# A change to a kernel

A Trainium2 kernel in Tile. Each change is traced through the code before it is run; then its result is given, and at the end why.

## The inputs

From the reference program:

~~~python
D_MODEL = 2048
BATCH = 1
SEQ = 256
DEPTH = 1
ATTN_HEADS = 16
ATTN_HEAD_DIM = D_MODEL // ATTN_HEADS
ATTN_WIDTH = ATTN_HEADS * ATTN_HEAD_DIM
DILATED_PATTERNS = ((128, 1), (512, 4), (2048, 16))
ATTN_BLOCK = 128
SSM_EXPAND = 2
SSM_INNER = SSM_EXPAND * D_MODEL
SSM_HEAD_DIM = 64
SSM_HEADS = SSM_INNER // SSM_HEAD_DIM
SSM_GROUPS = 8
SSM_STATE = 128
SSM_CONV = 4
SSM_CHUNK = 128
SSM_CONV_DIM = SSM_INNER + 2 * SSM_GROUPS * SSM_STATE
RMS_EPS = 1e-6
IN_SIZES = (ATTN_WIDTH, ATTN_WIDTH, ATTN_WIDTH, ATTN_WIDTH,
            SSM_INNER, SSM_CONV_DIM, SSM_HEADS, D_MODEL, D_MODEL)
N_IN = 4 * ATTN_WIDTH + SSM_INNER + SSM_CONV_DIM + SSM_HEADS + 2 * D_MODEL
kernel_name = 'hybrid_dilated_attn_ssd_block'
_drawn_inputs = setup_inputs
def setup_inputs(seed: int = 0) -> dict:
    key = jax.random.key(seed)
    ks = jax.random.split(key, 16)
    f32 = jnp.float32
    def dense(k, fan_in, fan_out):
        return jax.random.normal(k, (DEPTH, fan_in, fan_out), f32) * fan_in ** -0.5
    def gain(k, n):
        return 1.0 + 0.02 * jax.random.normal(k, (DEPTH, n), f32)
    x = jax.random.normal(ks[0], (BATCH, SEQ, D_MODEL), f32)
    norm_w = gain(ks[1], D_MODEL)
    w_in = dense(ks[2], D_MODEL, N_IN)
    conv_w = jax.random.normal(ks[3], (DEPTH, SSM_CONV, SSM_CONV_DIM), f32) * SSM_CONV ** -0.5
    conv_b = 0.01 * jax.random.normal(ks[4], (DEPTH, SSM_CONV_DIM), f32)
    u = jax.random.uniform(ks[5], (DEPTH, SSM_HEADS), f32)
    dt0 = jnp.exp(u * (math.log(0.1) - math.log(0.001)) + math.log(0.001))
    dt_bias = dt0 + jnp.log(-jnp.expm1(-dt0))
    a_log = jnp.log(jax.random.uniform(ks[6], (DEPTH, SSM_HEADS), f32, 1.0, 16.0))
    d_skip = gain(ks[7], SSM_HEADS)
    ssm_norm_w = gain(ks[8], SSM_INNER)
    w_attn_branch = dense(ks[9], ATTN_WIDTH, D_MODEL)
    w_ssm_branch = dense(ks[10], SSM_INNER, D_MODEL)
    w_out = dense(ks[11], D_MODEL, D_MODEL)
    final_norm_w = 1.0 + 0.02 * jax.random.normal(ks[12], (D_MODEL,), f32)
    return {'x': x, 'norm_w': norm_w, 'w_in': w_in, 'conv_w': conv_w, 'conv_b': conv_b,
            'dt_bias': dt_bias, 'a_log': a_log, 'd_skip': d_skip, 'ssm_norm_w': ssm_norm_w,
            'w_attn_branch': w_attn_branch, 'w_ssm_branch': w_ssm_branch, 'w_out': w_out,
            'final_norm_w': final_norm_w}
def setup_inputs(seed=0):
    import zlib
    import numpy as np
    out = dict(_drawn_inputs(seed))
    spreads = {}
    factors = {'norm_w': 3.446,
     'conv_b': 27.121,
     'd_skip': 64.0,
     'ssm_norm_w': 28.607,
     'final_norm_w': 8.424}
    for name, (base, spread) in spreads.items():
        noise = np.random.default_rng([zlib.crc32(name.encode()), seed]).standard_normal(out[name].shape)
        drawn = base * np.exp(spread * noise) if base else spread * noise
        out[name] = jnp.asarray(drawn.astype(out[name].dtype))
    for name, factor in factors.items():
        out[name] = (out[name] * factor).astype(out[name].dtype)
    return out
~~~

## The kernel

This version passes the check below.

~~~python
from contextlib import ExitStack
import numpy as np
import concourse.bass as bass
import concourse.tile as tile
from concourse import mybir
from concourse._compat import with_exitstack
F32 = mybir.dt.float32
F32R = mybir.dt.float32r
AF = mybir.ActivationFunctionType
ALU = mybir.AluOpType
PSUM = bass.MemoryType.PSUM
P = 128
S = 256
D = 2048
NH = 16
INNER = 4096
GROUPS = 8
SH = 64
EPS = 1e-6
KT = D // P
UNIT = 1024
UK = 8
UB = 2
SCALE = float(P) ** -0.5
N_RAW = 6
DT_LAG, CB_LAG, GT_LAG, TURN_LAG, Y_LAG, S_LAG = 2, 2, 1, 2, 3, 2
NEG = -1.0e30
OFF_Q, OFF_K, OFF_V, OFF_ZA = 0, D, 2 * D, 3 * D
OFF_ZS = 4 * D
OFF_X = OFF_ZS + INNER
OFF_B = OFF_X + INNER
OFF_C = OFF_B + GROUPS * P
OFF_DT = OFF_C + GROUPS * P
OFF_GA = OFF_DT + SH
OFF_GS = OFF_GA + D
def weight_plan():
    plan = []
    def cols(tag, src, off, n_kt):
        plan.append((tag, "a", src, off, n_kt, P))
    for g in range(GROUPS):
        cols(("B", g), "w_in", OFF_B + g * P, KT)
        cols(("C", g), "w_in", OFF_C + g * P, KT)
        if g == 0:
            plan.append((("dt", 0), "a", "w_in", OFF_DT, KT, SH))
        for t in range(4 * g, 4 * g + 4):
            cols(("xs", t), "w_in", OFF_X + t * P, KT)
            cols(("zs", t), "w_in", OFF_ZS + t * P, KT)
            if t % 2:
                cols(("gs", t // 2), "w_in", OFF_GS + (t // 2) * P, KT)
    for c in range(4):
        plan.append((("v", c), "b", "w_in", OFF_V + c * 512, KT, 512))
    for d in range(16):
        cols(("ssm", d), "w_ssm_branch", d * P, 2 * KT)
    for h in range(NH):
        cols(("q", h), "w_in", OFF_Q + h * P, KT)
        cols(("k", h), "w_in", OFF_K + h * P, KT)
        cols(("za", h), "w_in", OFF_ZA + h * P, KT)
    for d in range(16):
        cols(("ga", d), "w_in", OFF_GA + d * P, KT)
    for d in range(16):
        cols(("attn", d), "w_attn_branch", d * P, KT)
    for c in range(4):
        plan.append((("out", c), "b", "w_out", c * 512, KT, 512))
    return plan
PLAN = weight_plan()
FIRST = {}
N_UNITS = 0
for _tag, _form, _src, _off, _nkt, _w in PLAN:
    FIRST[_tag] = N_UNITS
    N_UNITS += _nkt * _w // UNIT
def lay_weights(mats):
    out = np.empty((N_UNITS, P, UNIT), np.float32)
    for tag, form, src, off, n_kt, w in PLAN:
        m = mats[src][:, off : off + w]
        uk = UNIT // w
        n = n_kt // uk
        out[FIRST[tag] : FIRST[tag] + n] = m.reshape(n, uk, P, w).transpose(0, 2, 1, 3).reshape(n, P, UNIT)
    return out
N_PK = 16 + 4 * 48 + 48 + 32 + 32 + 2
def lay_params(norm_w, conv_w, conv_b, ssm_norm_w, d_skip, dt_bias, a_log):
    pk = np.zeros((P, N_PK), np.float32)
    pk[:, 0:16] = norm_w.reshape(16, P).T
    pk[:, 16:208] = conv_w.reshape(4, 48, P).transpose(2, 0, 1).reshape(P, 192)
    pk[:, 208:256] = conv_b.reshape(48, P).T
    pk[:, 256:288] = ssm_norm_w.reshape(32, P).T
    pk[:64, 288:320] = d_skip.reshape(32, 2)[:, 0][None, :]
    pk[64:, 288:320] = d_skip.reshape(32, 2)[:, 1][None, :]
    pk[:SH, 320] = dt_bias
    pk[:SH, 321] = a_log
    return pk
N_CST = 384 * 3 + 128 * 3
def constants():
    i = np.arange(P)[:, None]
    j2 = np.arange(S)[None, :]
    cst = np.zeros((P, N_CST), np.float32)
    dist = np.concatenate([i - np.arange(P)[None, :], i + P - j2], axis=1)
    m1 = (dist >= 0) & (dist <= 128)
    m2 = (dist >= 0) & (dist % 4 == 0)
    m3 = (dist >= 0) & (dist % 16 == 0)
    count = m1.astype(np.float32) + m2 + m3
    cst[:, 0:384] = np.where(count > 0, -dist, NEG)
    cst[:, 384:768] = count
    tri = (i <= np.arange(P)[None, :]).astype(np.float32)
    cst[:, 768:896] = tri
    cst[:, 896:1024] = 1.0
    cst[:, 1024:1152] = tri
    cst[:, 1152:1280] = np.eye(P)
    cst[:, 1280:1408] = 1.0
    cst[127, 1408:1536] = 1.0
    return cst
@with_exitstack
def hybrid_block(ctx: ExitStack, tc: tile.TileContext, wall, xt, x, pk_d, cst_d, fw_d, out):
    nc = tc.nc
    ve, ac, gp, pe = nc.vector, nc.scalar, nc.gpsimd, nc.tensor
    cpool = ctx.enter_context(tc.tile_pool(name="const", bufs=1))
    stream = ctx.enter_context(tc.tile_pool(name="stream", bufs=4))
    ev = ctx.enter_context(tc.tile_pool(name="ev", bufs=2))
    big = ctx.enter_context(tc.tile_pool(name="big", bufs=1))
    dram = ctx.enter_context(tc.tile_pool(name="dram", bufs=1, space=bass.MemoryType.DRAM))
    ps = ctx.enter_context(tc.tile_pool(name="ps", bufs=1, space=PSUM))
    XT = big.tile([P, KT, 2 * S], F32R, name="XT", tag="xm")
    pk = cpool.tile([P, N_PK], F32, name="pk", tag="pk")
    cst = cpool.tile([P, N_CST], F32, name="cst", tag="cst")
    dist_c, count_c = cst[:, 0:384], cst[:, 384:768]
    mask3 = cst[:, 768:1152]
    ident = cst[:, 1152:1280]
    ones = cst[:, 1280:1408]
    sel = cst[:, 1408:1536]
    nw, dsk = pk[:, 256:288], pk[:, 288:320]
    half = cpool.tile([P, 2], F32, name="half", tag="half")
    gp.memset(half, -0.5)
    def bank(tag, bufs, name):
        return ps.tile([P, 512], F32, name=name, tag=tag, bufs=bufs)
    loaded = {}
    def load(n):
        loaded[n] = stream.tile([P, UNIT], F32, name=f"w{n}", tag="w", bufs=5)
        nc.sync.dma_start(loaded[n], wall[n])
    def unit(n, shape):
        if n not in loaded:
            load(n)
        w = loaded.pop(n)
        h = stream.tile([P, UNIT], F32R, name=f"h{n}", tag="h", bufs=3)
        ac.activation(h, w, AF.Copy)
        l = stream.tile([P, UNIT], F32R, name=f"l{n}", tag="l", bufs=3)
        ve.tensor_tensor(l, w, h.bitcast(F32), ALU.subtract)
        k, m = shape
        return h.rearrange("p (k m) -> p k m", k=k), l.rearrange("p (k m) -> p k m", k=k)
    def split(src, hi, lo, scale=1.0):
        ac.activation(hi, src, AF.Copy, scale=scale)
        if isinstance(scale, float):
            ve.tensor_tensor(lo, src, hi.bitcast(F32), ALU.subtract)
        else:
            ve.scalar_tensor_tensor(lo, src, scale, hi.bitcast(F32), ALU.mult, ALU.subtract)
    now = [0]
    due = []
    def after(ticks, f):
        due.append((now[0] + ticks, f))
    def tick(final=False):
        now[0] += 1
        while True:
            ready = [d for d in due if final or d[0] <= now[0]]
            if not ready:
                break
            d = min(ready, key=lambda e: e[0])
            due.remove(d)
            d[1]()
    def gemm_a(tag, xs_of, n_kt=KT, width=P):
        tick()
        name = f"{tag[0]}{tag[1]}"
        acc = bank("g", 4, f"ps_{name}")
        first = FIRST[tag]
        uk = UNIT // width
        for u in range(n_kt // uk):
            h, l = unit(first + u, (uk, width))
            for kk in range(uk):
                kt = u * uk + kk
                m = xs_of(kt)
                pe.matmul(acc[:width], h[:, kk, :], m, start=(kt == 0), stop=False)
                pe.matmul(acc[:width, S:], l[:, kk, :], m[:, :S], start=False, stop=(kt == n_kt - 1))
        return acc
    raw_left = [N_RAW]
    def project(tag, width=P):
        raw = raw_left[0] > 0
        raw_left[0] -= 1
        src = yT[0] if raw else XT
        return gemm_a(tag, lambda kt: src[:, kt, :], width=width), raw
    def evac(acc, out_ap, name, scale=1.0, raw=False):
        lo = ev.tile([P, S], F32, name=f"lo_{name}", tag="lo", bufs=2)
        ac.activation(lo, acc[:, S:], AF.Copy, scale=scale)
        if scale == 1.0:
            ve.tensor_tensor(out_ap, acc[:, :S], lo, ALU.add)
        else:
            ve.scalar_tensor_tensor(out_ap, acc[:, :S], scale, lo, ALU.mult, ALU.add)
        if raw:
            ve.tensor_tensor(out_ap, out_ap, rx, ALU.mult)
    def half_silu(h, out_ap, name):
        th = ev.tile([P, S], F32, name=f"th_{name}", tag="th", bufs=2)
        ac.activation(th, h, AF.Tanh)
        ve.scalar_tensor_tensor(out_ap, th, 1.0, h, ALU.add, ALU.mult)
    def gate(acc, out_ap, name, raw=False):
        h = ev.tile([P, S], F32, name=f"gh_{name}", tag="eh", bufs=2)
        evac(acc, h, name, raw=raw)
        ac.activation(h, h, AF.Tanh, scale=0.5)
        ve.tensor_scalar(out_ap, h, 0.5, 0.5, ALU.mult, ALU.add)
    def gemm_b(tag, xt_tile):
        name = f"{tag[0]}{tag[1]}"
        accs = [bank("g", 4, f"ps_{name}_{i}") for i in range(2)]
        first = FIRST[tag]
        for u in range(KT // UB):
            h, l = unit(first + u, (UB, 512))
            for kk in range(UB):
                kt = u * UB + kk
                for i in range(2):
                    xh = xt_tile[:, kt, i * P : (i + 1) * P]
                    xl = xt_tile[:, kt, S + i * P : S + (i + 1) * P]
                    pe.matmul(accs[i], xh, h[:, kk, :], start=(kt == 0), stop=False)
                    pe.matmul(accs[i], xh, l[:, kk, :], start=False, stop=False)
                    pe.matmul(accs[i], xl, h[:, kk, :], start=False, stop=(kt == KT - 1))
        return accs
    def rsqrt_rows(sqs, n, name):
        tot = bank("m1", 2, f"tot_{name}")
        for i in range(2):
            for j, sq in enumerate(sqs):
                pe.matmul(
                    tot[:, 2 * i : 2 * i + 2], sq[:, i * P : (i + 1) * P], ones[:, 0:2],
                    start=(j == 0), stop=(j == len(sqs) - 1),
                )
        var = ev.tile([P, 2], F32, name=f"var_{name}", tag="var", bufs=1)
        ve.tensor_scalar(var, tot[:, 0:4:2], 1.0 / n, EPS, ALU.mult, ALU.add)
        r = ev.tile([P, 2], F32, name=f"r_{name}", tag="rr", bufs=1)
        gp.tensor_tensor(r, var, half, ALU.pow)
        diag = ev.tile([P, S], F32, name=f"diag_{name}", tag="eh", bufs=2)
        rb = bank("m2", 2, f"rb_{name}")
        for i in range(2):
            ve.tensor_scalar(diag[:, i * P : (i + 1) * P], ident, r[:, i : i + 1], None, ALU.mult)
            pe.matmul(rb[:, i * P : (i + 1) * P], ones, diag[:, i * P : (i + 1) * P], start=True, stop=True)
        return rb
    early = big.tile([P, 28, S], F32, name="early", tag="yo1")
    xr, dts = early[:, :KT, :], early[:SH, KT:, :]
    yT = [big.tile([P, KT, 2 * S], F32R, name="yT0", tag="yo0")]
    rx = cpool.tile([P, S], F32, name="rx", tag="rx")
    nc.sync.dma_start(pk[:, :KT], pk_d[:, :KT])
    for c in range(4):
        cs = slice(4 * c, 4 * c + 4)
        nc.sync.dma_start(xr[:, cs, :], xt[:, cs, :])
        if c < 2:
            load(c)
        for kt in range(4 * c, 4 * c + 4):
            split(xr[:, kt], yT[0][:, kt, :S], yT[0][:, kt, S:], scale=pk[:, kt : kt + 1])
    nc.sync.dma_start(cst, cst_d)
    nc.sync.dma_start(pk[:, KT:], pk_d[:, KT:])
    sg_s = big.tile([P, 16, S], F32, name="sg_s", tag="sgs")
    for c in range(4):
        cs = slice(4 * c, 4 * c + 4)
        gp.tensor_tensor(sg_s[:, cs], xr[:, cs], xr[:, cs], ALU.mult)
    rb = rsqrt_rows([sg_s[:, kt] for kt in range(KT)], D, "x")
    ve.tensor_copy(rx, rb[:, :S])
    cw = cpool.tile([P, 240], F32, name="cw", tag="cw")
    ve.tensor_scalar(cw, pk[:, 16:256], 0.5, None, ALU.mult)
    def norm_x(c):
        cs = slice(4 * c, 4 * c + 4)
        gp.tensor_tensor(xr[:, cs], xr[:, cs], rx.unsqueeze(1).to_broadcast([P, 4, S]), ALU.mult)
        for kt in range(4 * c, 4 * c + 4):
            split(xr[:, kt], XT[:, kt, :S], XT[:, kt, S:], scale=pk[:, kt : kt + 1])
    for c in range(4):
        after(2 + c, lambda c=c: norm_x(c))
    ssq = cpool.tile([P, S], F32, name="ssq", tag="ssq")
    gp.memset(ssq, 0.0)
    dtT = cpool.tile([P, 2, SH], F32, name="dtT", tag="dtT")
    acT = cpool.tile([P, 2, SH], F32, name="acT", tag="acT")
    crT = cpool.tile([P, SH], F32, name="crT", tag="crT")
    acum_d = dram.tile([SH, S], F32, name="acum_d", tag="acum_d")
    with tc.tile_pool(name="ssm", bufs=2) as sp:
        def dt_chain(acc):
            used = []
            def tmp():
                used.append(0)
                return dts[:, len(used) - 1, :]
            raw, neg, e, z, s, pl, lo, dt, da, ac_t, one = (tmp() for _ in range(11))
            ac.activation(lo, acc[:SH, S:], AF.Copy)
            ve.tensor_tensor(raw, acc[:SH, :S], lo, ALU.add)
            ve.tensor_tensor(raw, raw, rx[:SH], ALU.mult)
            ve.tensor_scalar(raw, raw, pk[:SH, 320:321], None, ALU.add)
            ve.scalar_tensor_tensor(neg, raw, -1.0, raw, ALU.mult, ALU.max)
            ac.activation(e, neg, AF.Exp, scale=-1.0)
            ve.tensor_scalar(s, e, 2.0, None, ALU.add)
            ve.reciprocal(z, s)
            ve.tensor_tensor(z, z, e, ALU.mult)
            ve.tensor_tensor(s, z, z, ALU.mult)
            ve.tensor_scalar(pl, s, 1.0 / 17.0, None, ALU.mult)
            for n in (15, 13, 11, 9, 7, 5, 3):
                ve.scalar_tensor_tensor(pl, pl, 1.0 / n, s, ALU.add, ALU.mult)
            ve.scalar_tensor_tensor(pl, pl, 1.0, z, ALU.add, ALU.mult)
            ve.tensor_scalar(raw, raw, 0.0, None, ALU.max)
            ve.scalar_tensor_tensor(dt, pl, 2.0, raw, ALU.mult, ALU.add)
            a = cpool.tile([SH, 1], F32, name="a_neg", tag="a_neg")
            ac.activation(a, pk[:SH, 321:322], AF.Exp)
            ve.tensor_scalar(da, dt, a, -1.0, ALU.mult, ALU.mult)
            gp.memset(one, 1.0)
            for c in range(2):
                cs = slice(c * P, (c + 1) * P)
                ve.tensor_tensor_scan(ac_t[:, cs], one[:, cs], da[:, cs], 0.0, ALU.mult, ALU.add)
            nc.sync.dma_start(acum_d, ac_t)
            after(DT_LAG, lambda: dt_turn(dt, ac_t))
        def dt_turn(dt, ac_t):
            tp = bank("m1", 2, "dt_tp")
            for i, src in enumerate((dt, ac_t)):
                for c in range(2):
                    o = (2 * i + c) * SH
                    pe.transpose(tp[:, o : o + SH], src[:, c * P : (c + 1) * P], ident[:SH, :SH])
            ve.tensor_copy(dtT, tp[:, 0:128].rearrange("p (c h) -> p c h", c=2))
            ve.tensor_copy(acT, tp[:, 128:256].rearrange("p (c h) -> p c h", c=2))
            lastb = bank("m2", 2, "lastb")
            pe.matmul(lastb[:, :SH], sel, acT[:, 0], start=True, stop=True)
            ve.tensor_tensor(crT, acT[:, 0], lastb[:, :SH], ALU.subtract)
        def conv(proj, ct, out_ap, name):
            acc, late = proj
            raw = sp.tile([P, 260], F32, name=f"raw_{name}", tag="raw", bufs=2)
            gp.memset(raw[:, 0:4], 0.0)
            evac(acc, raw[:, 4:], name, raw=late)
            h = ev.tile([P, S], F32, name=f"cv_{name}", tag="eh", bufs=2)
            ac.activation(h, raw[:, 4:], AF.Identity, scale=cw[:, 144 + ct : 145 + ct], bias=cw[:, 192 + ct : 193 + ct])
            for k in range(3):
                ve.scalar_tensor_tensor(
                    h, raw[:, 1 + k : 1 + k + S], cw[:, 48 * k + ct : 48 * k + ct + 1], h, ALU.mult, ALU.add
                )
            half_silu(h, out_ap, name)
        def make_cb(g, bt, ct_, cb):
            p = bank("m1", 2, f"cbp{g}")
            pe.matmul(p[:, :S], bt[:, :P], ct_, start=True, stop=True)
            pe.matmul(p[:, S : S + P], bt[:, P:], ct_[:, P:], start=True, stop=True)
            ve.tensor_tensor(cb, p[:, :384], mask3, ALU.mult)
        def decays(t, cb, gt):
            acb = sp.tile([P, 2, S], F32, name=f"acb{t}", tag="acb", bufs=2)
            nc.sync.dma_start(acb, acum_d[2 * t : 2 * t + 2, :].partition_broadcast(P))
            for j in range(2):
                h = 2 * t + j
                for o, c, sc in ((0, 0, acT[:, 0]), (P, 1, crT), (2 * P, 1, acT[:, 1])):
                    ve.tensor_scalar(
                        gt[:, j, o : o + P], acb[:, j, c * P : (c + 1) * P], sc[:, h : h + 1], 0.0,
                        ALU.subtract, ALU.min,
                    )
            ac.activation(gt, gt, AF.Exp)
            gp.tensor_tensor(gt, gt, cb.unsqueeze(1).to_broadcast([P, 2, 384]), ALU.mult)
        def turn(t, xs, xdt):
            tp = bank("m1", 2, f"xtp{t}")
            for c in range(2):
                pe.transpose(tp[:, c * P : (c + 1) * P], xs[:, c * P : (c + 1) * P], ident)
            ve.tensor_tensor(
                xdt,
                tp[:, :S].rearrange("p (c j e) -> p c j e", c=2, j=2),
                dtT[:, :, 2 * t : 2 * t + 2].unsqueeze(3).to_broadcast([P, 2, 2, 64]),
                ALU.mult,
            )
        def scan(t, xs, zs, xdt, gt):
            yp = bank("m2", 2, f"yp{t}")
            for j in range(2):
                pe.matmul(yp[64 * j : 64 * j + 64, :S], xdt[:, 0, j, :], gt[:, j, :S], start=True, stop=False)
            for j in range(2):
                pe.matmul(yp[64 * j : 64 * j + 64, P:S], xdt[:, 1, j, :], gt[:, j, S:384], start=False, stop=True)
            y1 = sp.tile([P, S], F32, name=f"y1_{t}", tag="y1", bufs=2)
            ve.scalar_tensor_tensor(y1, xs, dsk[:, t : t + 1], yp[:, :S], ALU.mult, ALU.add)
            ve.tensor_tensor(y1, y1, zs, ALU.mult)
            y2 = sp.tile([P, S], F32, name=f"y2_{t}", tag="y2", bufs=1)
            gp.tensor_tensor(y2, y1, y1, ALU.mult)
            gp.tensor_tensor(ssq, ssq, y2, ALU.add)
            if t == 16:
                yT.append(big.tile([P, KT, 2 * S], F32R, name="yT1", tag="yo1"))
            dst = yT[t // 16]
            split(y1, dst[:, t % 16, :S], dst[:, t % 16, S:], scale=nw[:, t : t + 1])
        for g in range(GROUPS):
            bt = sp.tile([P, S], F32, name=f"bt{g}", tag="bt", bufs=2)
            ct_ = sp.tile([P, S], F32, name=f"ct{g}", tag="ct", bufs=2)
            cb = sp.tile([P, 384], F32, name=f"cb{g}", tag="cb", bufs=2)
            conv(project(("B", g)), 32 + g, bt, f"B{g}")
            conv(project(("C", g)), 40 + g, ct_, f"C{g}")
            after(CB_LAG, lambda a=(g, bt, ct_, cb): make_cb(*a))
            if g == 0:
                dt_chain(project(("dt", 0), SH)[0])
            for t in range(4 * g, 4 * g + 4):
                xs = sp.tile([P, S], F32, name=f"xs{t}", tag="xs", bufs=4)
                zs = sp.tile([P, S], F32, name=f"zs{t}", tag="zs", bufs=4)
                gt = sp.tile([P, 2, 384], F32, name=f"gt{t}", tag="gt", bufs=2)
                xdt = sp.tile([P, 2, 2, 64], F32, name=f"xdt{t}", tag="xdt", bufs=3)
                conv(project(("xs", t)), t, xs, f"x{t}")
                late = 2 if t == 0 else 0
                after(late + GT_LAG, lambda a=(t, cb, gt): decays(*a))
                after(late + TURN_LAG, lambda a=(t, xs, xdt): turn(*a))
                after(late + Y_LAG, lambda a=(t, xs, zs, xdt, gt): scan(*a))
                acc, late = project(("zs", t))
                zh = ev.tile([P, S], F32, name=f"zh{t}", tag="eh", bufs=2)
                evac(acc, zh, f"z{t}", scale=0.5, raw=late)
                half_silu(zh, zs, f"z{t}")
                if t % 2:
                    acc, late = project(("gs", t // 2))
                    gate(acc, sg_s[:, t // 2, :], f"gs{t // 2}", raw=late)
        tick(final=True)
    with tc.tile_pool(name="att", bufs=2) as ap:
        vt = ap.tile([P, 2, D], F32, name="vt", tag="vt", bufs=1)
        for c in range(4):
            accs = gemm_b(("v", c), XT)
            for i in range(2):
                ac.activation(vt[:, i, c * 512 : (c + 1) * 512], accs[i], AF.Copy)
        rb = rsqrt_rows([ssq], INNER, "y")
        rs = cpool.tile([P, S], F32, name="rs", tag="rx")
        ve.tensor_copy(rs, rb[:, :S])
        for d in range(16):
            gp.tensor_tensor(sg_s[:, d, :], sg_s[:, d, :], rs, ALU.mult)
        for d in range(16):
            acc = gemm_a(("ssm", d), lambda kt: yT[kt // 16][:, kt % 16, :], n_kt=2 * KT)
            h = ev.tile([P, S], F32, name=f"sh{d}", tag="eh", bufs=2)
            evac(acc, h, f"s{d}")
            ve.tensor_tensor(sg_s[:, d, :], sg_s[:, d, :], h, ALU.mult)
        oaT = big.tile([P, 16, 2 * S], F32R, name="oaT", tag="yo0")
        def scores(h, q, k, p):
            sps = bank("m1", 2, f"sps{h}")
            pe.matmul(sps[:, :P], q[:, :P], k[:, :P], start=True, stop=True)
            pe.matmul(sps[:, P:384], q[:, P:], k, start=True, stop=True)
            t = ap.tile([P, 384], F32, name=f"t{h}", tag="t", bufs=2)
            slope = 2.0 ** (-8.0 * (h + 1) / NH)
            ve.scalar_tensor_tensor(t, dist_c, slope / SCALE, sps[:, :384], ALU.mult, ALU.add)
            st = ap.tile([P, 8], F32, name=f"st{h}", tag="st", bufs=2)
            parts = ((0, P), (P, 384))
            for i, (a, b) in enumerate(parts):
                ve.tensor_reduce(st[:, i : i + 1], t[:, a:b], mybir.AxisListType.X, ALU.max)
            ve.tensor_scalar(st[:, 2:4], st[:, 0:2], -SCALE, None, ALU.mult)
            for i, (a, b) in enumerate(parts):
                ac.activation(p[:, a:b], t[:, a:b], AF.Exp, scale=SCALE, bias=st[:, 2 + i : 3 + i])
            for i, (a, b) in enumerate(parts):
                ve.scalar_tensor_tensor(
                    p[:, a:b], p[:, a:b], 1.0, count_c[:, a:b], ALU.mult, ALU.mult,
                    accum_out=st[:, 4 + i : 5 + i],
                )
            ve.reciprocal(st[:, 6:8], st[:, 4:6])
            for i, (a, b) in enumerate(parts):
                ve.tensor_scalar(p[:, a:b], p[:, a:b], st[:, 6 + i : 7 + i], None, ALU.mult)
        def turn_p(h, p, pT):
            tps = bank("m1", 2, f"ptp{h}")
            for i in range(3):
                pe.transpose(tps[:, i * P : (i + 1) * P], p[:, i * P : (i + 1) * P], ident)
            ac.activation(pT, tps[:, :384], AF.Copy)
        def mix(h, pT, za):
            ops = bank("m2", 2, f"ops{h}")
            hs = slice(h * P, (h + 1) * P)
            pe.matmul(ops[:, :S], vt[:, 0, hs], pT[:, :S], start=True, stop=False)
            pe.matmul(ops[:, P:S], vt[:, 1, hs], pT[:, S:384], start=False, stop=True)
            o = ap.tile([P, S], F32, name=f"o{h}", tag="o", bufs=2)
            ve.tensor_tensor(o, ops[:, :S], za, ALU.mult)
            split(o, oaT[:, h, :S], oaT[:, h, S:])
        for h in range(NH):
            q, k = (ap.tile([P, S], F32, name=f"{n}T{h}", tag=f"{n}T", bufs=2) for n in "qk")
            for n, d in (("q", q), ("k", k)):
                evac(project((n, h))[0], d, f"{n}{h}")
            p = ap.tile([P, 384], F32, name=f"p{h}", tag="p", bufs=2)
            pT = ap.tile([P, 384], F32, name=f"pT{h}", tag="pT", bufs=2)
            za = ap.tile([P, S], F32, name=f"za{h}", tag="za", bufs=3)
            after(S_LAG, lambda a=(h, q, k, p): scores(*a))
            after(S_LAG + 2, lambda a=(h, p, pT): turn_p(*a))
            after(S_LAG + 3, lambda a=(h, pT, za): mix(*a))
            zh = ev.tile([P, S], F32, name=f"zah{h}", tag="eh", bufs=2)
            evac(project(("za", h))[0], zh, f"za{h}", scale=0.5)
            half_silu(zh, za, f"za{h}")
        sg_a = big.tile([P, 16, S], F32, name="sg_a", tag="yo1")
        for d in range(16):
            gate(project(("ga", d))[0], sg_a[:, d, :], f"ga{d}")
        tick(final=True)
    with tc.tile_pool(name="fin", bufs=2) as fp:
        fin = fp.tile([P, 2, D], F32, name="fin", tag="fin", bufs=1)
        nc.sync.dma_start(fin, x.rearrange("(i p) d -> p i d", p=P))
        fw = fp.tile([P, D], F32, name="fw", tag="fw", bufs=1)
        nc.sync.dma_start(fw, fw_d.partition_broadcast(P))
        mT = big.tile([P, KT, 2 * S], F32R, name="mT", tag="xm")
        for d in range(16):
            acc = gemm_a(("attn", d), lambda kt: oaT[:, kt, :])
            h = ev.tile([P, S], F32, name=f"ah{d}", tag="eh", bufs=2)
            evac(acc, h, f"a{d}")
            ve.tensor_tensor(h, sg_a[:, d, :], h, ALU.mult)
            ve.tensor_tensor(h, sg_s[:, d, :], h, ALU.add)
            split(h, mT[:, d, :S], mT[:, d, S:])
        fs = fp.tile([P, 12], F32, name="fs", tag="fs", bufs=1)
        junk = fp.tile([P, 512], F32, name="junk", tag="junk", bufs=1)
        for c in range(4):
            accs = gemm_b(("out", c), mT)
            cs = slice(c * 512, (c + 1) * 512)
            for i in range(2):
                ve.tensor_tensor(fin[:, i, cs], fin[:, i, cs], accs[i], ALU.add)
                ac.activation(junk, fin[:, i, cs], AF.Square, accum_out=fs[:, 4 * i + c : 4 * i + c + 1])
                ve.tensor_tensor(fin[:, i, cs], fin[:, i, cs], fw[:, cs], ALU.mult)
        ve.tensor_reduce(fs[:, 8:10], fs[:, 0:8].rearrange("p (i c) -> p i c", i=2), mybir.AxisListType.X, ALU.add)
        ve.tensor_scalar(fs[:, 8:10], fs[:, 8:10], 1.0 / D, EPS, ALU.mult, ALU.add)
        gp.tensor_tensor(fs[:, 10:12], fs[:, 8:10], half, ALU.pow)
        for c in range(4):
            cs = slice(c * 512, (c + 1) * 512)
            ve.tensor_scalar(fin[:, 0, cs], fin[:, 0, cs], fs[:, 10:11], None, ALU.mult)
            ac.activation(fin[:, 1, cs], fin[:, 1, cs], AF.Copy, scale=fs[:, 11:12])
            for i in range(2):
                nc.sync.dma_start(out[i * P : (i + 1) * P, cs], fin[:, i, cs])
def kernel(x, norm_w, w_in, conv_w, conv_b, dt_bias, a_log, d_skip, ssm_norm_w,
           w_attn_branch, w_ssm_branch, w_out, final_norm_w):
    import concourse.bacc as bacc
    from concourse.bass_utils import run_bass_kernel_spmd
    x2 = np.ascontiguousarray(np.asarray(x)[0])
    mats = {
        "w_in": np.asarray(w_in)[0],
        "w_attn_branch": np.asarray(w_attn_branch)[0],
        "w_ssm_branch": np.asarray(w_ssm_branch)[0],
        "w_out": np.asarray(w_out)[0],
    }
    small = [np.asarray(a)[0] for a in (norm_w, conv_w, conv_b, ssm_norm_w, d_skip, dt_bias, a_log)]
    arrays = {
        "wall": lay_weights(mats),
        "xt": np.ascontiguousarray(x2.T.reshape(KT, P, S).transpose(1, 0, 2)),
        "x": x2,
        "pk": lay_params(*small),
        "cst": constants(),
        "fw": np.ascontiguousarray(np.asarray(final_norm_w)),
    }
    nc = bacc.Bacc("TRN2", target_bir_lowering=False, num_devices=1)
    args = [
        nc.dram_tensor(f"in_{n}", a.shape, mybir.dt.from_np(a.dtype), kind="ExternalInput").ap()
        for n, a in arrays.items()
    ]
    out = nc.dram_tensor("out_0", (S, D), F32, kind="ExternalOutput").ap()
    with tile.TileContext(nc) as tc:
        hybrid_block(tc, *args, out)
    r = run_bass_kernel_spmd(nc, [{f"in_{n}": a for n, a in arrays.items()}], core_ids=[0])
    return r.results[0]["out_0"].reshape(1, S, D)
~~~

## The check

Each version is built for the chip and then run in the instruction-level simulator with its race detector on. The run must end, and the outputs must be finite and agree with the reference within bounds. A version can fail by a data race, a semaphore race, a deadlock, NaN or inf, wrong values, a read of memory that it has not written, or a refusal by the build. The simulator fills memory that was never written with NaN and refuses most reads of bytes that still belong to an earlier tile. Tile gives a tile its slot at its first write; tiles of one tag take their slots in the order in which the code first writes them, while other ready work may be reordered; a deadlock over slots is found when the kernel is built.

## Change 1, to the kernel above

~~~diff
--- before.py
+++ after.py
@@ -23,7 +23,11 @@
 UB = 2
 SCALE = float(P) ** -0.5
 N_RAW = 6
-DT_LAG, CB_LAG, GT_LAG, TURN_LAG, Y_LAG, S_LAG = 2, 2, 1, 2, 3, 2
+HOLD = 3
+N_WARM = 5
+POOL_L = (1,)
+X_CUTS = ((0, 2), (2, 4), (4, 8), (8, 16))
+DT_LAG, CB_LAG, GT_LAG, TURN_LAG, Y_LAG, S_LAG = 2, 3, 1, 3, 4, 2
 NEG = -1.0e30
 OFF_Q, OFF_K, OFF_V, OFF_ZA = 0, D, 2 * D, 3 * D
 OFF_ZS = 4 * D
@@ -132,17 +136,22 @@
     def bank(tag, bufs, name):
         return ps.tile([P, 512], F32, name=name, tag=tag, bufs=bufs)
     loaded = {}
-    def load(n):
-        loaded[n] = stream.tile([P, UNIT], F32, name=f"w{n}", tag="w", bufs=5)
-        nc.sync.dma_start(loaded[n], wall[n])
+    def load(n, cuts=(0, UNIT)):
+        if n not in loaded:
+            loaded[n] = stream.tile([P, UNIT], F32, name=f"w{n}", tag="w", bufs=5)
+        for a, b in zip(cuts, cuts[1:]):
+            nc.sync.dma_start(loaded[n][:, a:b], wall[n, :, a:b])
     def unit(n, shape):
         if n not in loaded:
             load(n)
         w = loaded.pop(n)
         h = stream.tile([P, UNIT], F32R, name=f"h{n}", tag="h", bufs=3)
-        ac.activation(h, w, AF.Copy)
         l = stream.tile([P, UNIT], F32R, name=f"l{n}", tag="l", bufs=3)
-        ve.tensor_tensor(l, w, h.bitcast(F32), ALU.subtract)
+        cuts = (0, UNIT // 2, UNIT) if n == 0 else (0, UNIT)
+        for a, b in zip(cuts, cuts[1:]):
+            ac.activation(h[:, a:b], w[:, a:b], AF.Copy)
+            eng = gp if n in POOL_L else ve
+            eng.tensor_tensor(l[:, a:b], w[:, a:b], h[:, a:b].bitcast(F32), ALU.subtract)
         k, m = shape
         return h.rearrange("p (k m) -> p k m", k=k), l.rearrange("p (k m) -> p k m", k=k)
     def split(src, hi, lo, scale=1.0):
@@ -202,20 +211,25 @@
         evac(acc, h, name, raw=raw)
         ac.activation(h, h, AF.Tanh, scale=0.5)
         ve.tensor_scalar(out_ap, h, 0.5, 0.5, ALU.mult, ALU.add)
-    def gemm_b(tag, xt_tile):
+    def gemm_b(tag, xt_tile, hold=1):
         name = f"{tag[0]}{tag[1]}"
         accs = [bank("g", 4, f"ps_{name}_{i}") for i in range(2)]
         first = FIRST[tag]
-        for u in range(KT // UB):
-            h, l = unit(first + u, (UB, 512))
-            for kk in range(UB):
-                kt = u * UB + kk
-                for i in range(2):
-                    xh = xt_tile[:, kt, i * P : (i + 1) * P]
-                    xl = xt_tile[:, kt, S + i * P : S + (i + 1) * P]
-                    pe.matmul(accs[i], xh, h[:, kk, :], start=(kt == 0), stop=False)
-                    pe.matmul(accs[i], xh, l[:, kk, :], start=False, stop=False)
-                    pe.matmul(accs[i], xl, h[:, kk, :], start=False, stop=(kt == KT - 1))
+        n_u = KT // UB
+        runs = [[u] for u in range(n_u - hold)] + [list(range(n_u - hold, n_u))]
+        for us in runs:
+            hl = {u: unit(first + u, (UB, 512)) for u in us}
+            kts = [u * UB + kk for u in us for kk in range(UB)]
+            steps = [(kt, i) for kt in kts for i in range(2)]
+            if len(us) > 1:
+                steps.sort(key=lambda e: e[1])
+            for kt, i in steps:
+                h, l = (a[:, kt % UB, :] for a in hl[kt // UB])
+                xh = xt_tile[:, kt, i * P : (i + 1) * P]
+                xl = xt_tile[:, kt, S + i * P : S + (i + 1) * P]
+                pe.matmul(accs[i], xh, h, start=(kt == 0), stop=False)
+                pe.matmul(accs[i], xh, l, start=False, stop=False)
+                pe.matmul(accs[i], xl, h, start=False, stop=(kt == KT - 1))
         return accs
     def rsqrt_rows(sqs, n, name):
         tot = bank("m1", 2, f"tot_{name}")
@@ -239,13 +253,23 @@
     xr, dts = early[:, :KT, :], early[:SH, KT:, :]
     yT = [big.tile([P, KT, 2 * S], F32R, name="yT0", tag="yo0")]
     rx = cpool.tile([P, S], F32, name="rx", tag="rx")
+    a_neg = cpool.tile([SH, 1], F32, name="a_neg", tag="a_neg")
+    ac.activation(a_neg, half[:SH, 0:1], AF.Exp)
+    ssq = cpool.tile([P, S], F32, name="ssq", tag="ssq")
+    gp.memset(ssq, 0.0)
+    warm = bank("m2", 2, "warm")
+    for _ in range(N_WARM):
+        pe.matmul(warm[:, :S], ssq[:, :P], ssq, start=True, stop=True)
     nc.sync.dma_start(pk[:, :KT], pk_d[:, :KT])
-    for c in range(4):
-        cs = slice(4 * c, 4 * c + 4)
-        nc.sync.dma_start(xr[:, cs, :], xt[:, cs, :])
-        if c < 2:
-            load(c)
-        for kt in range(4 * c, 4 * c + 4):
+    for a, b in X_CUTS:
+        nc.sync.dma_start(xr[:, a:b, :], xt[:, a:b, :])
+        if a == 0:
+            load(0, (0, UNIT // 2))
+        elif a == 2:
+            load(0, (UNIT // 2, UNIT))
+        elif a == 4:
+            load(1)
+        for kt in range(a, b):
             split(xr[:, kt], yT[0][:, kt, :S], yT[0][:, kt, S:], scale=pk[:, kt : kt + 1])
     nc.sync.dma_start(cst, cst_d)
     nc.sync.dma_start(pk[:, KT:], pk_d[:, KT:])
@@ -253,10 +277,11 @@
     for c in range(4):
         cs = slice(4 * c, 4 * c + 4)
         gp.tensor_tensor(sg_s[:, cs], xr[:, cs], xr[:, cs], ALU.mult)
-    rb = rsqrt_rows([sg_s[:, kt] for kt in range(KT)], D, "x")
-    ve.tensor_copy(rx, rb[:, :S])
     cw = cpool.tile([P, 240], F32, name="cw", tag="cw")
-    ve.tensor_scalar(cw, pk[:, 16:256], 0.5, None, ALU.mult)
+    def find_rx():
+        rb = rsqrt_rows([sg_s[:, kt] for kt in range(KT)], D, "x")
+        ve.tensor_copy(rx, rb[:, :S])
+        ve.tensor_scalar(cw, pk[:, 16:256], 0.5, None, ALU.mult)
     def norm_x(c):
         cs = slice(4 * c, 4 * c + 4)
         gp.tensor_tensor(xr[:, cs], xr[:, cs], rx.unsqueeze(1).to_broadcast([P, 4, S]), ALU.mult)
@@ -264,8 +289,6 @@
             split(xr[:, kt], XT[:, kt, :S], XT[:, kt, S:], scale=pk[:, kt : kt + 1])
     for c in range(4):
         after(2 + c, lambda c=c: norm_x(c))
-    ssq = cpool.tile([P, S], F32, name="ssq", tag="ssq")
-    gp.memset(ssq, 0.0)
     dtT = cpool.tile([P, 2, SH], F32, name="dtT", tag="dtT")
     acT = cpool.tile([P, 2, SH], F32, name="acT", tag="acT")
     crT = cpool.tile([P, SH], F32, name="crT", tag="crT")
@@ -293,9 +316,8 @@
             ve.scalar_tensor_tensor(pl, pl, 1.0, z, ALU.add, ALU.mult)
             ve.tensor_scalar(raw, raw, 0.0, None, ALU.max)
             ve.scalar_tensor_tensor(dt, pl, 2.0, raw, ALU.mult, ALU.add)
-            a = cpool.tile([SH, 1], F32, name="a_neg", tag="a_neg")
-            ac.activation(a, pk[:SH, 321:322], AF.Exp)
-            ve.tensor_scalar(da, dt, a, -1.0, ALU.mult, ALU.mult)
+            ac.activation(a_neg, pk[:SH, 321:322], AF.Exp)
+            ve.tensor_scalar(da, dt, a_neg, -1.0, ALU.mult, ALU.mult)
             gp.memset(one, 1.0)
             for c in range(2):
                 cs = slice(c * P, (c + 1) * P)
@@ -372,7 +394,10 @@
             bt = sp.tile([P, S], F32, name=f"bt{g}", tag="bt", bufs=2)
             ct_ = sp.tile([P, S], F32, name=f"ct{g}", tag="ct", bufs=2)
             cb = sp.tile([P, 384], F32, name=f"cb{g}", tag="cb", bufs=2)
-            conv(project(("B", g)), 32 + g, bt, f"B{g}")
+            proj = project(("B", g))
+            if g == 0:
+                find_rx()
+            conv(proj, 32 + g, bt, f"B{g}")
             conv(project(("C", g)), 40 + g, ct_, f"C{g}")
             after(CB_LAG, lambda a=(g, bt, ct_, cb): make_cb(*a))
             if g == 0:
@@ -477,23 +502,30 @@
             ve.tensor_tensor(h, sg_a[:, d, :], h, ALU.mult)
             ve.tensor_tensor(h, sg_s[:, d, :], h, ALU.add)
             split(h, mT[:, d, :S], mT[:, d, S:])
-        fs = fp.tile([P, 12], F32, name="fs", tag="fs", bufs=1)
-        junk = fp.tile([P, 512], F32, name="junk", tag="junk", bufs=1)
+        fs = fp.tile([P, 2, 8], F32, name="fs", tag="fs", bufs=1)
         for c in range(4):
-            accs = gemm_b(("out", c), mT)
+            accs = gemm_b(("out", c), mT, hold=HOLD if c == 3 else 1)
             cs = slice(c * 512, (c + 1) * 512)
             for i in range(2):
+                f = fs[:, i]
                 ve.tensor_tensor(fin[:, i, cs], fin[:, i, cs], accs[i], ALU.add)
-                ac.activation(junk, fin[:, i, cs], AF.Square, accum_out=fs[:, 4 * i + c : 4 * i + c + 1])
+                jk = fp.tile([P, 512], F32, name=f"junk{c}{i}", tag="junk", bufs=2)
+                ac.activation(jk, fin[:, i, cs], AF.Square, accum_out=f[:, c : c + 1])
                 ve.tensor_tensor(fin[:, i, cs], fin[:, i, cs], fw[:, cs], ALU.mult)
-        ve.tensor_reduce(fs[:, 8:10], fs[:, 0:8].rearrange("p (i c) -> p i c", i=2), mybir.AxisListType.X, ALU.add)
-        ve.tensor_scalar(fs[:, 8:10], fs[:, 8:10], 1.0 / D, EPS, ALU.mult, ALU.add)
-        gp.tensor_tensor(fs[:, 10:12], fs[:, 8:10], half, ALU.pow)
-        for c in range(4):
-            cs = slice(c * 512, (c + 1) * 512)
-            ve.tensor_scalar(fin[:, 0, cs], fin[:, 0, cs], fs[:, 10:11], None, ALU.mult)
-            ac.activation(fin[:, 1, cs], fin[:, 1, cs], AF.Copy, scale=fs[:, 11:12])
-            for i in range(2):
+                if c == 2:
+                    ve.tensor_reduce(f[:, 4:5], f[:, 0:3], mybir.AxisListType.X, ALU.add)
+                    ve.tensor_scalar(f[:, 5:6], f[:, 4:5], 1.0 / D, EPS, ALU.mult, ALU.add)
+                if c == 3:
+                    ve.tensor_scalar(f[:, 6:7], f[:, 3:4], 1.0 / D, f[:, 5:6], ALU.mult, ALU.add)
+                    gp.tensor_tensor(f[:, 7:8], f[:, 6:7], half[:, 0:1], ALU.pow)
+        for i in range(2):
+            r = fs[:, i, 7:8]
+            for c in range(4):
+                cs = slice(c * 512, (c + 1) * 512)
+                if c % 2:
+                    ac.activation(fin[:, i, cs], fin[:, i, cs], AF.Copy, scale=r)
+                else:
+                    ve.tensor_scalar(fin[:, i, cs], fin[:, i, cs], r, None, ALU.mult)
                 nc.sync.dma_start(out[i * P : (i + 1) * P, cs], fin[:, i, cs])
 def kernel(x, norm_w, w_in, conv_w, conv_b, dt_bias, a_log, d_skip, ssm_norm_w,
            w_attn_branch, w_ssm_branch, w_out, final_norm_w):
~~~

### Trace

1. The hunks in order.
 - Constants: `CB_LAG` 2→3, `TURN_LAG` 2→3, `Y_LAG` 3→4; new `HOLD`, `N_WARM`, `POOL_L`, `X_CUTS`.
 - `load` and `unit`: unit 0 is loaded and split in two halves, and unit 1's low part moves to `gp`; tags `w` (5), `h` (3), `l` (3).
 - `gemm_b`: new `hold`; the last units are grouped by `i`; banks of tag `g`.
 - Prologue: `a_neg` and `ssq` are allocated early, with five warm matmuls into an `m2` bank; `xt` is loaded by `X_CUTS`.
 - `find_rx` holds the row statistics and `cw`, and is called after the matmuls of `("B", 0)`.
 - `dt_chain` reuses `a_neg`.
 - Final block: `fs` becomes `[P, 2, 8]`, `junk` gets two buffers, and the variance is formed in two pieces.

2. Lags, first group. `gemm_a` calls `tick()` first, and `after` adds its lag to the tick reached.
 - B0 is tick 1 and C0 is tick 2, so `make_cb(0)` is due at 5.
 - dt is tick 3, so `dt_turn` is due at 5.
 - xs0 is tick 4 with `late` = 2: `decays(0)` is due at 7, `turn(0)` at 9, `scan(0)` at 10.
 - zs0 is tick 5: `norm_x(3)`, `make_cb(0)` and `dt_turn` run.
 - xs1 is tick 6 with `late` = 0: due at 7, 9 and 10.
 - zs1 is tick 7: `decays(0)` and `decays(1)` run, with `cb`, `acT` and `crT` all written at tick 5.

 Group 0 closes.

3. Slots of `gt` (2 buffers) around that point. xs2 is tick 9, so `decays(2)` is due at 10, the same tick as `scan(0)` and `scan(1)`. `min` takes the first of equal entries in list order, and both scans were appended earlier (ticks 4 and 6). `gt2` is therefore first written after `scan(0)` has been emitted. xs3 is tick 11, with `decays(3)` and `turn(2)` at 12 and `scan(2)` at 13; `gt3` takes the slot of `gt1`, whose reader `scan(1)` ran at 10. No slot cycle here.

4. Lags, second group. gs1 is tick 13, B1 is tick 14 and C1 is tick 15. The line `after(CB_LAG, lambda a=(g, bt, ct_, cb): make_cb(*a))` runs after C1 at tick 15, so `make_cb(1)` is due at 18.
 - xs4 is tick 16, and `late = 2 if t == 0 else 0` gives 0, so `after(late + GT_LAG, ...)` puts `decays(4)` at 17.
 - zs4 is tick 17, and the loop in `tick` takes only entries with `d[0] <= now[0]`. `decays(4)` runs; `make_cb(1)`, due at 18, does not.
 - xs5 is tick 18, and only now does `make_cb(1)` run.

 Is some other writer of this `cb` earlier? The tile is `cb{g}`, created anew in each group by `sp.tile(..., tag="cb", bufs=2)`. Its only write is `ve.tensor_tensor(cb, p[:, :384], mask3, ALU.mult)` in `make_cb`. Its reader in `decays(4)` is `gp.tensor_tensor(gt, gt, cb.unsqueeze(1).to_broadcast([P, 2, 384]), ALU.mult)`. The read is traced at tick 17 and the first write at tick 18.

 With the old lag of 2 `make_cb(1)` was due at 17 too, and stood ahead of `decays(4)` in `due`, so it ran first. The extra tick removes exactly that. Followed to the failure: `cb1` has no written bytes, and no slot from a first write, when `decays(4)` reads it.

5. Does the scheduler repair this? Dependencies follow the traced accesses: a read traced before the write becomes a write-after-read, so the write of `cb1` is ordered after the read, never before it. `cb1` would be the second buffer of its tag, and `cb0` lies in the first, so no written data of this tag stands there either.

6. Later groups. A middle one, g = 4, repeats the pattern: C at tick T, `make_cb` at T+3, the next xs at T+1, its `decays` at T+2. The last, g = 7, is the same: every group from 1 to 7 has its first `decays` one tick too early. Group 0 escapes through `late` = 2 and the dt projection.

7. `unit` and `load`. w0 is written in columns 0–511 and 512–1023 by two loads before `unit(0)` reads those halves; `n not in loaded` keeps one tile. `l1` on `gp` has SBUF operands only, and the Trainium skill bars that engine from PSUM alone among the memories here. Closes.

8. Prologue. `a_neg` is first written from `half`, which `gp.memset(half, -0.5)` fills; `dt_chain` overwrites it with `Exp` of `pk[:SH, 321:322]` before `da` reads it. The warm matmuls read `ssq` after its memset, and nothing reads their bank; each has `start=True`. `X_CUTS` covers 0–16 without gaps. Closes.

9. `find_rx`. It runs at tick 1, after B0's matmuls, and writes `rx` and `cw`; `conv(proj, 32 + g, bt, ...)` reads them next. `norm_x(0)` is due at 2 and reads `rx` afterwards. `sg_s` was filled with squares in the prologue, and gate 0 first overwrites it at tick 8. The `cst` and `pk` loads precede. Closes.

10. `gemm_b` with `hold=3`. `n_u` is 8, so the runs are units 0 to 4 singly and then 5, 6, 7 together. Three `h` and three `l` tiles are live at once, which equals three buffers, and the earlier ones end with matmuls already emitted. Sorting by `i` keeps `kt` ascending, so `start` at `kt` 0 and `stop` at `kt` 15 stay in place, and the two groups lie in separate banks. Closes.

11. Final block. `f[:, 0:3]` is written for c = 0, 1, 2 before the reduce at c = 2. At c = 3, `f[:, 6:7]` is f3/D plus f5, where f5 is (f0+f1+f2)/D + EPS; this is the same mean. The pow reads `half[:, 0:1]`. Columns 4 to 7 are each written before they are read. Closes.

12. Remaining slots. `xs` and `zs` have four buffers: `scan(4)` is due at 20, and xs8 is far later. `xdt` has three: `turn(4)` at 19 and `scan(4)` at 20 leave at most two live. No cycle.

13. Weighing. The single fault is in step 4. It is fixed by the tick counts, so it holds on every schedule: the multiplication in `decays(4)` uses `cb1` before anything has written it. If bytes were fetched they would be NaN fill, but the read of unwritten memory is what comes first. Forecast: the version fails with a read of a tile that has not been written.

Verdict before the run: it reads memory that it has not written, or goes out of bounds (chance of passing: 3 in 100).

### Result

The version read memory that it had not written, or went out of bounds.

~~~text
RuntimeError: Attempt to read data for sbuf tensor cb1_1081 (id: 169) accessed memory that's uninitialized
~~~

## Trying a fix

Step 4 found this fault: `cb1` in the message is the group 1 tile, multiplied in `decays(4)` at tick 17 while `make_cb(1)` waits for 18. The repair must trace that write first in groups 1 to 7; only `CB_LAG` delays it, so that value returns to 2.

~~~diff
--- before.py
+++ after.py
@@ -28,5 +28,5 @@
 POOL_L = (1,)
 X_CUTS = ((0, 2), (2, 4), (4, 8), (8, 16))
-DT_LAG, CB_LAG, GT_LAG, TURN_LAG, Y_LAG, S_LAG = 2, 3, 1, 3, 4, 2
+DT_LAG, CB_LAG, GT_LAG, TURN_LAG, Y_LAG, S_LAG = 2, 2, 1, 3, 4, 2
 NEG = -1.0e30
 OFF_Q, OFF_K, OFF_V, OFF_ZA = 0, D, 2 * D, 3 * D
~~~

`make_cb(1)` and `decays(4)` are both due at tick 17, and the earlier entry in `due` runs first, so `cb1` is written before its read. Later groups repeat these offsets. The longer turn and scan lags stay: `scan(4)` at 20 precedes `gt6` at 22, and `scan(5)` precedes `decays(6)` at 22. No space is added. A second fault hidden in the prologue or the final block is the remaining risk. Chance of passing: 93 in 100.

The patched version passed the check.

The run confirms that with `make_cb(1)` back at tick 17 the read finds written bytes and no other fault shows in the simulator; the patched version was not run on a chip. The patch cures the fault and gives up only the extra tick of `CB_LAG`. Another place to mend, not run, is `late = 2 if t == 0 else 0`, raised to 1 for the first `t` of later groups.

## Why change 1 failed

Dependencies follow the order in which accesses are emitted, and in this code `tick` emits what is due, so a tile's deferred write has to fall due before its deferred reader, or at the same tick and stand ahead of it in `due`. With `CB_LAG` 2 the two tied, and `min` took the entry appended earlier. A chip would be harmed as well: the program itself multiplies by the tile before computing it, so `gt` and `yp` would take whatever the bytes held (not run).

The trace in hindsight. The forecast was right. Step 4 decided it, with ticks 15, 16, 17 and 18 that recount correctly, as do step 6's pattern for groups 1 to 7 and the slot counts of steps 3 and 12. Step 5 rested partly on a guess about where the builder would place `cb1`; the message confirms only that its bytes were uninitialised. The trace named no second fault. The patched version keeps the `load` and `unit`, prologue, `find_rx`, `hold` and final-block changes, along with the longer turn and scan lags, so the closings of steps 7 to 11 agree with a simulator pass, which settles nothing about the chip.

To carry over. When lags of deferred emissions change, recount for every group, not only the first, the tick of each tile's write and of its first read, and settle ties by the order in which the entries were appended. Here group 0's extra dt projection and `late` hid an inversion that began at group 1.
